# A change to a kernel

A Trainium2 kernel in Tile for eight cores. Each change is traced through the code before it is run; then its result is given, and at the end why.

## The inputs

From the reference program:

~~~python
D_MODEL = 1024
BATCH = 1
SEQ = 512
DEPTH = 2
GRID_W = 64
CTX_LEN = 256
MIX_WIDTH = D_MODEL
RET_WIDTH = MIX_WIDTH // 2
RET_HEADS = 8
RET_HEAD_DIM = RET_WIDTH // RET_HEADS
FOURIER_WIDTH = MIX_WIDTH // 4
FOURIER_GROUPS = 4
CONV_WIDTH = MIX_WIDTH // 4
CONV_GROUPS = 4
CHUNK = 128
ROPE_BASE = 10000.0
FFN_HIDDEN = ((8 * D_MODEL // 3 + 127) // 128) * 128
EPS = 1e-6
Q0 = 0
K0 = Q0 + RET_WIDTH
V0 = K0 + RET_WIDTH
G0 = V0 + RET_WIDTH
F0 = G0 + RET_WIDTH
CB0 = F0 + FOURIER_WIDTH
CC0 = CB0 + CONV_WIDTH
CH0 = CC0 + CONV_WIDTH
IN_WIDTH = CH0 + CONV_WIDTH
kernel_name = 'hybrid_retention_fourier_shortconv_dit'
_drawn_inputs = setup_float32
def setup_float32(seed: int = 0) -> dict:
    key = jax.random.key(0)
    ks = jax.random.split(key, 14)
    f32 = jnp.float32
    def nrm(k, shape, scale):
        return jax.random.normal(k, shape, f32) * scale
    base = np.log(2.0 ** (5.0 + np.arange(RET_HEADS)) - 1.0).astype(np.float32)
    return {
        'x': nrm(ks[0], (BATCH, SEQ, D_MODEL), 1.0),
        'c': nrm(ks[1], (BATCH, D_MODEL), 1.0),
        'ctx': nrm(ks[2], (BATCH, CTX_LEN, D_MODEL), 1.0),
        'c_ctx': nrm(ks[3], (D_MODEL,), 1.0),
        'w_mod': nrm(ks[4], (DEPTH, D_MODEL, 6 * D_MODEL), D_MODEL ** -0.5),
        'b_mod': nrm(ks[5], (DEPTH, 6 * D_MODEL), 0.02),
        'w_in': nrm(ks[6], (DEPTH, D_MODEL, IN_WIDTH), D_MODEL ** -0.5),
        'ret_decay_logit': jnp.asarray(base) + nrm(ks[7], (DEPTH, 2, RET_HEADS), 0.1),
        'mix_conv_w': nrm(ks[8], (DEPTH, 3, CONV_WIDTH), 3 ** -0.5),
        'w_out': nrm(ks[9], (DEPTH, MIX_WIDTH, D_MODEL), MIX_WIDTH ** -0.5),
        'ffn_w_up': nrm(ks[10], (DEPTH, D_MODEL, 2 * FFN_HIDDEN), D_MODEL ** -0.5),
        'ffn_conv_w': nrm(ks[11], (DEPTH, 3, 2 * FFN_HIDDEN), 3 ** -0.5),
        'ffn_w_down': nrm(ks[12], (DEPTH, FFN_HIDDEN, D_MODEL), FFN_HIDDEN ** -0.5),
        'final_norm_g': 1.0 + nrm(ks[13], (D_MODEL,), 0.05),
    }
def setup_float32(seed=0):
    import zlib
    import numpy as np
    out = dict(_drawn_inputs(seed))
    spreads = {}
    factors = {}
    for name, (base, spread) in spreads.items():
        noise = np.random.default_rng([zlib.crc32(name.encode()), seed]).standard_normal(out[name].shape)
        drawn = base * np.exp(spread * noise) if base else spread * noise
        out[name] = __import__('jax').numpy.asarray(drawn.astype(out[name].dtype))
    for name, factor in factors.items():
        out[name] = (out[name] * factor).astype(out[name].dtype)
    return out
def setup_inputs():
    return {k: jnp.asarray(v).astype(jnp.bfloat16) for k, v in setup_float32(0).items()}
~~~

## The kernel

This version passes the check below.

~~~python
import numpy as np
import ml_dtypes
import concourse.bass as bass
from concourse import mybir
F32 = mybir.dt.float32
BF = mybir.dt.bfloat16
ALU = mybir.AluOpType
ACTF = mybir.ActivationFunctionType
AXES = ("core_a", "core_b", "hbm")
GROUPS = [list(range(8))]
EPS = 1e-6
HP = 352
PS = (128, 128, 96)
def input_shard_spec():
    return {
        "c": (None, AXES),
        "c_ctx": (AXES,),
        "w_mod": (None, AXES, None),
        "ret_decay_logit": (None, None, AXES),
        "mix_conv_w": (None, None, AXES),
        "ffn_w_down": (None, AXES, None),
    }
def _bf(a):
    return np.ascontiguousarray(a.astype(ml_dtypes.bfloat16))
def _tables():
    tau = np.arange(256)[:, None].astype(np.float64)
    s = np.arange(256)[None, :].astype(np.float64)
    ae = 2 * np.pi * tau * (2 * s) / 512
    ao = 2 * np.pi * tau * (2 * s + 1) / 512
    dft = np.stack([np.cos(ae), -np.sin(ae), np.cos(ao), -np.sin(ao)], axis=1)
    dft = dft.reshape(2, 128, 4, 256).transpose(1, 0, 2, 3)
    c = np.arange(64)[:, None].astype(np.float64)
    ch = np.zeros((8, 64, 64))
    for r in range(8):
        cp = (r % 2) * 32 + np.arange(32)[None, :]
        ch[r, :, :32] = np.cos(2 * np.pi * c * cp / 64) / 8
        ch[r, :, 32:] = np.sin(2 * np.pi * c * cp / 64) / 8
    t = np.arange(512)
    freq = 10000.0 ** (-np.arange(16) / 16.0)
    ang = np.concatenate([(t // 64)[:, None] * freq, (t % 64)[:, None] * freq], axis=1).T
    cos = np.tile(np.cos(ang), (4, 1))
    sin = np.concatenate([-np.sin(ang), np.sin(ang)] * 2, axis=0)
    rope = np.stack([cos, sin], axis=1)
    perm = np.zeros((128, 128))
    for m in range(128):
        b, d = divmod(m, 64)
        perm[b * 64 + (d + 32) % 64, m] = 1.0
    misc = np.concatenate([np.eye(128), perm], axis=1)
    return _bf(dft), _bf(ch), _bf(rope), _bf(misc)
def kernel(tc, ins, outs):
    nc = tc.nc
    out = outs[0]
    dft_np, ch_np, rope_np, misc_np = _tables()
    dft_d = nc.inline_tensor(dft_np, name="dft_tab")
    ch_d = nc.inline_tensor(ch_np, name="ch_tab")
    rope_d = nc.inline_tensor(rope_np, name="rope_tab")
    misc_d = nc.inline_tensor(misc_np, name="misc_tab")
    pid = nc.sync.partition_id()
    import contextlib
    from concourse.mybir import EngineType as ET
    with contextlib.ExitStack() as es:
        es.enter_context(tc.manual_schedule(engines={ET.PE, ET.DVE, ET.Activation, ET.SP}))
        W = es.enter_context(tc.sbuf_pool(name="w", bufs=1))
        X = es.enter_context(tc.sbuf_pool(name="xch", bufs=1))
        T = es.enter_context(tc.sbuf_pool(name="tmp", bufs=2))
        PM = es.enter_context(tc.psum_pool(name="pm", bufs=4))
        PA = es.enter_context(tc.psum_pool(name="pa", bufs=2))
        PT = es.enter_context(tc.psum_pool(name="pt", bufs=1))
        PJ = es.enter_context(tc.psum_pool(name="pj", bufs=1))
        dma = nc.sync.dma_start
        V = nc.vector
        misc = W.tile([128, 256], BF, name="misc")
        cc_raw = W.tile([128, 2], BF, name="cc_raw")
        xnat = W.tile([128, 1024], BF, name="xnat")
        wmc = {}
        def load_wm(l, c):
            t = X.tile([128, 2048], BF, name=f"wm{l}{c}", tag="wm", bufs=3)
            dma(out=t[:], in_=ins["w_mod"][l, :, c * 2048:(c + 1) * 2048])
            wmc[l, c] = t
        brow = W.tile([96, 128], BF, name="brow")
        dl = W.tile([128, 4], BF, name="dl")
        cwrow = W.tile([6, 2, HP], BF, name="cwrow")
        grow = W.tile([8, 128], BF, name="grow")
        mcw = W.tile([128, 6], BF, name="mcw")
        rope = W.tile([128, 2, 512], BF, name="rope")
        dft = W.tile([128, 2, 4, 256], BF, name="dft")
        chd = W.tile([64, 64], BF, name="chd")
        wi = [W.tile([128, 8, 224], BF, name=f"wi{l}") for l in range(2)]
        wv = [W.tile([128, 8, 192], BF, name=f"wv{l}") for l in range(2)]
        wf = [W.tile([128, 8, 64], BF, name=f"wf{l}") for l in range(2)]
        wo = [W.tile([128, 1024], BF, name=f"wo{l}") for l in range(2)]
        wu = [W.tile([128, 8, 2, HP], BF, name=f"wu{l}") for l in range(2)]
        wd = [W.tile([128, 3, 1024], BF, name=f"wd{l}") for l in range(2)]
        def load_wi(l):
            src = ins["w_in"][l].rearrange("(k p) n -> p k n", p=128)
            dma(out=wf[l][:], in_=src[:, :, bass.ds((pid // 2) * 64 + 2048, 64)])
            for (w_, o, n, base) in ((wi, 0, 64, 0), (wi, 64, 64, 512), (wv, 0, 64, 1024), (wv, 128, 64, 1536)):
                dma(out=w_[l][:, :, o:o + n], in_=src[:, :, bass.ds(pid * 64 + base, n)])
            for (o, base) in ((192, 2304), (128, 2560), (160, 2816)):
                dma(out=wi[l][:, :, o:o + 32], in_=src[:, :, bass.ds(pid * 32 + base, 32)])
        def load_wo(l):
            dma(out=wo[l][0:64, :], in_=ins["w_out"][l, bass.ds(pid * 64, 64), :])
            dma(out=wo[l][96:128, :], in_=ins["w_out"][l, bass.ds(pid * 32 + 512, 32), :])
            dma(out=wo[l][64:96, :], in_=ins["w_out"][l, bass.ds(pid * 32 + 768, 32), :])
        def load_ffn(l, part):
            src = ins["ffn_w_up"][l].rearrange("(k p) n -> p k n", p=128)
            for k in range(0, 8, 4) if part == 0 else ():
                dma(out=wu[l][:, k:k + 4, 0, :], in_=src[:, k:k + 4, bass.ds(pid * HP, HP)])
                dma(out=wu[l][:, k:k + 4, 1, :], in_=src[:, k:k + 4, bass.ds(pid * HP + 2816, HP)])
            for k in range(3) if part else ():
                dma(out=wd[l][:PS[k], k, :], in_=ins["ffn_w_down"][l, 128 * k:128 * k + PS[k], :])
        nc.scalar.dma_start(out=cc_raw[:, 0:1], in_=ins["c"].rearrange("o p -> p o"))
        nc.scalar.dma_start(out=cc_raw[:, 1:2], in_=ins["c_ctx"].rearrange("(p o) -> p o", o=1))
        dma(out=xnat[0:32, :], in_=ins["ctx"][0, bass.ds(pid * 32, 32), :])
        dma(out=xnat[32:64, :], in_=ins["x"][0, bass.ds(pid * 32, 32), :])
        dma(out=xnat[64:96, :], in_=ins["x"][0, bass.ds(pid * 32 + 256, 32), :])
        load_wm(0, 0)
        dma(out=misc[:], in_=misc_d[:, :])
        dma(out=brow[:], in_=ins["b_mod"].rearrange("l (t c) -> (l t) c", c=128))
        dma(out=dl[:], in_=ins["ret_decay_logit"].rearrange("l d o -> o (l d)").broadcast_to([128, 4]))
        dma(out=chd[:], in_=ch_d[bass.ds(pid, 1), :, :].rearrange("o a b -> (o a) b"))
        load_wi(0)
        dma(out=mcw[0:32, :], in_=ins["mix_conv_w"].rearrange("l t c -> c (l t)"))
        ident = misc[:, 0:128]
        perm = misc[:, 128:256]
        def ag(dst, src, pat, stream):
            with tc.collective(replica_groups=GROUPS, shared_outs=[dst], sems=1, stream=stream) as cc:
                (r,) = cc.sems
                inc = cc.remote_dma_broadcast_einops(dst, src, remote_sem=r, repeat=pat)
                cc.wait_inc(r, inc, acquire=[dst])
        def ag2(dst, src, stream):
            with tc.collective(replica_groups=GROUPS, shared_outs=[dst[:]], sems=1, stream=stream) as cc:
                (r,) = cc.sems
                inc = cc.remote_dma_broadcast_einops(dst[:], src, remote_sem=r, repeat="R (p f) c -> S (R p) f c",
                                                     sizes={"f": 2})
                cc.wait_inc(r, inc, acquire=[dst[:]])
        def a2a(dst, src, stream):
            with tc.collective(replica_groups=GROUPS, shared_outs=[dst], sems=1, stream=stream) as cc:
                (r,) = cc.sems
                inc = cc.remote_dma_broadcast_einops(dst, src, remote_sem=r, rearrange="R p S f -> S p R f")
                cc.wait_inc(r, inc, acquire=[dst])
        BN = "CAB"
        I32 = mybir.dt.int32
        C0, C1, C2 = 0.63541677, -0.04858394, 0.00166861
        SV = float(np.sqrt(C2 * 2.0 ** -64))
        QA = C1 * 2.0 ** -64 / SV
        QB = C0 * 2.0 ** -64
        def neg_rsqrt(src, n, rows=128):
            xe = T.tile([rows, n], F32, name="rq_x", tag=f"rq_x{n}")
            t = T.tile([rows, n], F32, name="rq_t", tag=f"rq_t{n}")
            w = T.tile([rows, n], F32, name="rq_w", tag=f"rq_w{n}")
            r = T.tile([rows, n], F32, name="rq_r", tag=f"rq_r{n}", bufs=3)
            V.tensor_scalar(out=xe[:], in0=src, scalar1=EPS, scalar2=None, op0=ALU.add)
            V.tensor_scalar(out=t[:].bitcast(I32), in0=xe[:].bitcast(I32), scalar1=1, scalar2=-1,
                            op0=ALU.logical_shift_right, op1=ALU.bitwise_xor)
            V.scalar_tensor_tensor(out=w[:], in0=t[:], scalar=2.0 ** -64, in1=t[:], op0=ALU.mult, op1=ALU.mult)
            V.scalar_tensor_tensor(out=w[:], in0=w[:], scalar=SV * 2.0 ** -64, in1=xe[:], op0=ALU.mult, op1=ALU.mult)
            V.scalar_tensor_tensor(out=w[:], in0=w[:], scalar=QA, in1=w[:], op0=ALU.add, op1=ALU.mult)
            V.scalar_tensor_tensor(out=r[:], in0=w[:], scalar=QB, in1=t[:], op0=ALU.add, op1=ALU.mult)
            return r
        ones = W.tile([128, 128], BF, name="ones")
        V.memset(ones[:], 1.0 / 1024)
        lnb = W.tile([128, 1], F32, name="lnb")
        V.memset(lnb[:], float(np.log(0.125)))
        warm_ = W.tile([128, 512], BF, name="warm")
        V.memset(warm_[:], 0.0)
        dmy = W.tile([128, 1], F32, name="dmy")
        nc.scalar.activation(dmy[:], lnb[:], ACTF.Silu)
        cs = W.tile([128, 2], BF, name="cs")
        nc.scalar.activation(cs[:], cc_raw[:], ACTF.Silu)
        pj = PJ.tile([128, 512], F32, name="pj")
        def warm(n):
            for _ in range(n):
                nc.tensor.matmul(pj[:], lhsT=warm_[:, 0:128], rhs=warm_[:], start=True, stop=True)
        nb = W.tile([128, 96], F32, name="nb")
        mod = [W.tile([128, 48, 2], F32, name=f"mod{l}") for l in range(2)]
        mrc = {}
        def mods_send(l, t0, t1, stream):
            n = t1 - t0
            pm_ = PT.tile([128, n, 2], F32, name="pmod", tag="pt")
            for j in range(n):
                nc.tensor.matmul(pm_[:, j, :], lhsT=wmc[l, (t0 + j) // 16][:, ((t0 + j) % 16) * 128:((t0 + j) % 16 + 1) * 128],
                                 rhs=cs[:], start=True, stop=True)
            snd = X.tile([128, n * 2], F32, name=f"ms{l}_{t0}")
            rcv = X.tile([128, 8, n * 2], F32, name=f"mr{n}", tag="mr")
            V.tensor_copy(snd[:], pm_[:].rearrange("p a b -> p (a b)"))
            ag(rcv[:], snd[:], "R p f -> S p R f", stream)
            mrc[l, t0] = rcv
        def mods_recv(l, t0, t1):
            n = t1 - t0
            m = mod[l][:, t0:t1, :]
            V.tensor_reduce(out=m.rearrange("p a b -> p (a b)"), in_=mrc[l, t0][:].rearrange("p r f -> p f r"),
                            axis=mybir.AxisListType.X, op=ALU.add)
            V.tensor_tensor(out=m, in0=nb[:, l * 48 + t0:l * 48 + t1].unsqueeze(2).to_broadcast([128, n, 2]), in1=m,
                            op=ALU.subtract)
        sqn = T.tile([96, 1024], F32, name="sqn", bufs=1)
        msn = T.tile([96, 1], F32, name="msn", bufs=1)
        nc.scalar.activation(sqn[:], xnat[0:96, :], ACTF.Square, scale=1.0 / 32, accum_out=msn[:])
        rn = neg_rsqrt(msn[:], 1, 96)
        xh = T.tile([96, 1024], BF, name="xh", bufs=1)
        V.tensor_scalar(out=xh[:], in0=xnat[0:96, :], scalar1=rn[:], scalar2=None, op0=ALU.mult)
        mods_send(0, 0, 16, "M")
        def bt(ap):
            return ap.unsqueeze(2).to_broadcast([128, 8, 32])
        def bk(ap):
            return ap.unsqueeze(1).to_broadcast([128, 8, 32])
        ptx = PM.tile([128, 8, 96], BF, name="ptx", tag="mm")
        for k in range(8):
            nc.tensor.transpose(ptx[:, k, :], xh[:, k * 128:(k + 1) * 128], ident[0:96, 0:96])
        xg = []
        for b in range(3):
            hs = X.tile([128, 8, 32], BF, name=f"hs{b}")
            if b == 1:
                nc.scalar.copy(hs[:], ptx[:, :, 32 * b:32 * b + 32])
            else:
                V.tensor_copy(hs[:], ptx[:, :, 32 * b:32 * b + 32])
            hb = X.tile([128, 8, 8, 32], BF, name=f"h{b}")
            ag(hb[:], hs[:], "R p a b -> S p R a b", BN[b])
            xg.append(hb)
        xall = W.tile([128, 3, 8, 32], F32, name="xall")
        xr = [xall[:, b] for b in range(3)]
        xrp = {}
        def load_xr_pe():
            p = PM.tile([128, 8, 96], BF, name="ptr", tag="mm")
            for k in range(8):
                nc.tensor.transpose(p[:, k, :], xnat[0:96, k * 128:(k + 1) * 128], ident[0:96, 0:96])
            xrp[0] = p
        def load_xr_out():
            V.tensor_copy(xall[:].rearrange("p b k t -> p k b t"), xrp[0][:].rearrange("p k (b t) -> p k b t", b=3))
        z = W.tile([128, 4], F32, name="dz")
        za = W.tile([128, 4], F32, name="dza")
        ld = W.tile([128, 4], F32, name="ld")
        V.tensor_scalar(out=z[:], in0=dl[:], scalar1=0.0, scalar2=None, op0=ALU.min)
        V.scalar_tensor_tensor(out=za[:], in0=z[:], scalar=2.0, in1=dl[:], op0=ALU.mult, op1=ALU.subtract)
        nc.scalar.activation(za[:], za[:], ACTF.Exp)
        nc.scalar.activation(za[:], za[:], ACTF.Ln, bias=1.0)
        nl = W.tile([128, 4], F32, name="nl")
        eb_ = W.tile([128, 4], F32, name="eb_")
        def decay_scalars():
            V.tensor_tensor(out=ld[:], in0=z[:], in1=za[:], op=ALU.subtract)
            V.tensor_scalar(out=nl[:], in0=ld[:], scalar1=-1.0, scalar2=None, op0=ALU.mult)
            for l in range(2):
                V.tensor_scalar(out=eb_[:, 2 * l:2 * l + 1], in0=ld[:, 2 * l:2 * l + 1], scalar1=512.0,
                                scalar2=lnb[:], op0=ALU.mult, op1=ALU.add)
                V.tensor_scalar(out=eb_[:, 2 * l + 1:2 * l + 2], in0=ld[:, 2 * l + 1:2 * l + 2], scalar1=256.0,
                                scalar2=lnb[:], op0=ALU.mult, op1=ALU.add)
        pb = PT.tile([128, 96], BF, name="pb", tag="pt")
        nc.tensor.transpose(pb[:], brow[:], ident[0:96, 0:96])
        V.tensor_scalar(out=nb[:], in0=pb[:], scalar1=-1.0, scalar2=None, op0=ALU.mult)
        nbv = nb[:].rearrange("p (l s t) -> p l s t", l=2, s=6)
        for s_ in (1, 4):
            V.tensor_scalar(out=nbv[:, :, s_, :], in0=nbv[:, :, s_, :], scalar1=-1.0, scalar2=None, op0=ALU.add)
        NU = 896
        dif = X.tile([128, NU], F32, name="dif")
        nc.gpsimd.iota(dif[:], pattern=[[1, NU]], base=-384, channel_multiplier=-1,
                       allow_small_or_imprecise_dtypes=True)
        Gm = [W.tile([128, NU], BF, name=f"G{l}") for l in range(2)]
        Gc = [W.tile([128, 640], BF, name=f"Gc{l}") for l in range(2)]
        def mask_a(l):
            a = X.tile([128, NU], F32, name="ma", tag="wm", bufs=3)
            nc.scalar.activation(a[:], dif[:], ACTF.Copy, scale=ld[:, 2 * l:2 * l + 1])
            return a
        def mask_e(l):
            lf, nlb = ld[:, 2 * l:2 * l + 1], nl[:, 2 * l + 1:2 * l + 2]
            e1 = X.tile([128, 640], F32, name="e1")
            e2 = X.tile([128, 640], F32, name="e2")
            nc.scalar.activation(e1[:], dif[:, 0:640], ACTF.Exp, bias=eb_[:, 2 * l:2 * l + 1], scale=lf)
            nc.scalar.activation(e2[:], dif[:, 0:640], ACTF.Exp, bias=eb_[:, 2 * l + 1:2 * l + 2], scale=nlb)
            nc.gpsimd.tensor_tensor(out=Gc[l][:], in0=e1[:], in1=e2[:], op=ALU.add)
        def mask_min(l, a):
            V.scalar_tensor_tensor(out=a[:], in0=dif[:], scalar=nl[:, 2 * l + 1:2 * l + 2], in1=a[:],
                                   op0=ALU.mult, op1=ALU.min)
        def mask_fin(l, a):
            nc.scalar.activation(Gm[l][:], a[:], ACTF.Exp, bias=lnb[:])
            V.scalar_tensor_tensor(out=Gm[l][:, 384:512], in0=ident, scalar=0.125, in1=Gm[l][:, 384:512],
                                   op0=ALU.mult, op1=ALU.add)
        wfT_, = [{}]
        def prep_wi_a(l):
            wfT = T.tile([64, 8, 128], BF, name="wfT", bufs=1)
            p1 = PM.tile([64, 8, 128], BF, name="pwf", tag="mm")
            for k in range(8):
                nc.tensor.transpose(p1[:, k, :], wf[l][:, k, :], ident)
            V.tensor_copy(wfT[:], p1[:])
            wfT_[l] = wfT
        def prep_wi_b(l):
            p2 = PM.tile([128, 8, 64], F32, name="mm", tag="mm")
            for k in range(8):
                nc.tensor.matmul(p2[:, k, :], lhsT=wfT_[l][:, k, :], rhs=chd[:], start=True, stop=True)
            V.tensor_copy(wv[l][:, :, 64:128], p2[:])
        hbuf = {}
        psh = W.tile([128, 8, 2], F32, name="psh")
        def modulate(b, na=0, np_=0):
            s = 0 if b > 0 else 1
            hm = X.tile([128, 8, 256], BF, name=f"hm{b}", tag=f"rc{b}")
            for k in range(8):
                o_ = hm[:, k, :].rearrange("p (r t) -> p r t", r=8)
                sc_ = mod[0][:, 8 + k, s:s + 1]
                if k >= 8 - na:
                    nc.scalar.activation(o_, xg[b][:, :, k, :], ACTF.Identity, bias=psh[:, k, s:s + 1], scale=sc_)
                else:
                    eng = nc.gpsimd if k >= 8 - na - np_ else V
                    eng.tensor_scalar(out=o_, in0=xg[b][:, :, k, :], scalar1=sc_, scalar2=mod[0][:, k, s:s + 1],
                                      op0=ALU.mult, op1=ALU.subtract)
            hbuf[b] = hm[:].rearrange("p k t -> p k t")
        def gate(ap):
            V.memset(ap, 0.0)
        def loads0():
            gate(rope[0:1, 0, 0:1])
            dma(out=rope[:], in_=rope_d[:, :, :])
            load_wm(0, 1)
            load_wm(0, 2)
            cwsrc = ins["ffn_conv_w"].rearrange("l t c -> (l t) c")
            dma(out=cwrow[:, 0, :], in_=cwsrc[:, bass.ds(pid * HP, HP)])
            dma(out=cwrow[:, 1, :], in_=cwsrc[:, bass.ds(pid * HP + 2816, HP)])
            dma(out=dft[:], in_=dft_d[:, :, :, :])
            load_wo(0)
            load_ffn(0, 0)
            load_ffn(0, 1)
        mcwf = W.tile([128, 6], F32, name="mcwf")
        dg = W.tile([128, 6, 32], BF, name="dg")
        def prep_dg():
            nc.gpsimd.tensor_copy(mcwf[0:32, :], mcw[0:32, :])
            for j in range(6):
                nc.gpsimd.tensor_scalar(out=dg[0:32, j, :], in0=ident[0:32, 0:32], scalar1=mcwf[0:32, j:j + 1],
                                        scalar2=None, op0=ALU.mult)
        rbuf, upre = {}, {}
        def red(b, mod_sc=None):
            s = 0 if b > 0 else 1
            ps = PA.tile([128, 8, 32], F32, name="psum_r", tag="pa")
            rc = rbuf[b]
            for r in range(8):
                nc.tensor.matmul(ps[:].rearrange("p a b -> p (a b)"), lhsT=ident, rhs=rc[:, r, :],
                                 start=(r == 0), stop=(r == 7))
            V.tensor_tensor(out=xr[b], in0=xr[b], in1=ps[:], op=ALU.subtract)
            sq = T.tile([128, 8, 32], BF, name="sq", bufs=3)
            nc.scalar.activation(sq[:], xr[b], ACTF.Square)
            u = T.tile([128, 8, 32], F32, name="upre", bufs=3)
            nc.gpsimd.tensor_tensor(out=u[:], in0=xr[b], in1=bt(mod_sc(s)), op=ALU.mult)
            upre[b] = (sq, u)
        def sc_of(l, which):
            o = 24 * which + 8
            return lambda s: mod[l][:, o:o + 8, s]
        def stat(b):
            sq, u = upre[b]
            ps = PT.tile([128, 32], F32, name="pn", tag="pt")
            for k in range(8):
                nc.tensor.matmul(ps[:], lhsT=ones[:], rhs=sq[:, k, :], start=(k == 0), stop=(k == 7))
            return neg_rsqrt(ps[:], 32), u
        def nrm(b, l, which):
            s = 0 if b > 0 else 1
            rs, u = stat(b)
            h1 = T.tile([128, 8, 32], F32, name="h1")
            hs = X.tile([128, 32, 8] if which == 0 else [128, 8, 32], BF, name=f"hs{b}")
            hv = hs[:].rearrange("p t k -> p k t") if which == 0 else hs[:]
            V.tensor_tensor(out=h1[:], in0=u[:], in1=bk(rs[:]), op=ALU.mult)
            o = 24 * which
            V.tensor_tensor(out=hv, in0=h1[:], in1=bt(mod[l][:, o:o + 8, s]), op=ALU.subtract)
            if which == 0:
                hb = X.tile([128, 8, 32, 8], BF, name=f"h{b}")
                hbuf[b] = hb[:].rearrange("p r t k -> p k (r t)")
            else:
                hb = X.tile([128, 8, 8, 32], BF, name=f"h{b}")
                hbuf[b] = hb[:].rearrange("p r k t -> p k r t")
            ag(hb[:], hs[:], "R p a b -> S p R a b", BN[b])
        def proj_send(b, l, goff, lhs_fn, rhs_fn, nk):
            s = 0 if b > 0 else 1
            snd = X.tile([128, 8, 8, 32], BF, name=f"sd{b}")
            pss = []
            kg = [range(nk)] if nk < 3 else [range(nk - 1), [nk - 1]]
            for g, ks in enumerate(kg):
                for d in range(0, 8, 2):
                    if g == 0:
                        pss.append(PM.tile([128, 2, 256], F32, name="mm", tag="mm"))
                    ps = pss[d // 2]
                    for i in range(2):
                        for k in ks:
                            nc.tensor.matmul(ps[:, i, :], lhsT=lhs_fn(k, d + i), rhs=rhs_fn(k),
                                             start=(k == 0 and (nk == 1 or i == 0)),
                                             stop=(k == nk - 1 and (nk == 1 or i == 1)))
                    if g == len(kg) - 1:
                        for i in range(2):
                            o_ = snd[:, :, d + i, :]
                            i_ = ps[:, i, :].rearrange("p (s t) -> p s t", s=8)
                            g_ = mod[l][:, goff + d + i, s:s + 1]
                            if d // 2 % 2:
                                V.tensor_scalar(out=o_, in0=i_, scalar1=g_, scalar2=None, op0=ALU.mult)
                            else:
                                nc.scalar.activation(o_, i_, ACTF.Copy, scale=g_)
            rc = X.tile([128, 8, 256], BF, name=f"rc{b}")
            a2a(rc[:], snd[:].rearrange("p s d t -> p s (d t)"), BN[b])
            rbuf[b] = rc
        NB = (256, 512)
        qT = [W.tile([64, n], BF, name=f"qT{i}") for i, n in enumerate(NB)]
        kT = W.tile([64, 768], BF, name="kT")
        vf = W.tile([128, 6, 192], BF, name="vf")
        sg = W.tile([128, 6, 64], BF, name="sg")
        ccb = W.tile([96, 768], BF, name="ccb")
        zp = [W.tile([32, n + 2], BF, name=f"zp{i}") for i, n in enumerate(NB)]
        for i, n in enumerate(NB):
            nc.gpsimd.memset(zp[i][:, 0:1], 0.0)
            nc.gpsimd.memset(zp[i][:, n + 1:n + 2], 0.0)
        y = [W.tile([128, n], BF, name=f"y{i}") for i, n in enumerate(NB)]
        def hk(b, k):
            return hbuf[b][:, k]
        def inproj_a(b, l, kv_only=False):
            c0 = 256 * b
            ps = PM.tile([128, 256], F32, name="mm", tag="mm")
            for k in range(8):
                nc.tensor.matmul(ps[:], lhsT=wi[l][:, k, 0:128], rhs=hk(b, k), start=(k == 0), stop=(k == 7))
            if b == 0:
                if not kv_only:
                    nc.scalar.copy(qT[0][:, :], ps[0:64, :])
                nc.scalar.copy(kT[:, 0:256], ps[64:128, :])
            else:
                x0 = 256 * (b - 1)
                qk = T.tile([128, 256], BF, name="qk")
                nc.scalar.copy(qk[:], ps[:])
            if not kv_only:
                pc = PM.tile([96, 256], F32, name="mm", tag="mm")
                for k in range(8):
                    nc.tensor.matmul(pc[:], lhsT=wi[l][:, k, 128:224], rhs=hk(b, k), start=(k == 0), stop=(k == 7))
            if b > 0:
                pr = PA.tile([128, 256], F32, name="prope", tag="pa")
                nc.tensor.matmul(pr[:], lhsT=perm, rhs=qk[:], start=True, stop=True)
                ra = T.tile([128, 256], BF, name="ra")
                rb = T.tile([128, 256], BF, name="rb")
                V.tensor_tensor(out=ra[:], in0=qk[:], in1=rope[:, 0, x0:x0 + 256], op=ALU.mult)
                V.tensor_tensor(out=rb[:], in0=pr[:], in1=rope[:, 1, x0:x0 + 256], op=ALU.mult)
                V.tensor_tensor(out=qT[1][:, x0:x0 + 256], in0=ra[0:64, :], in1=rb[0:64, :], op=ALU.add)
                V.tensor_tensor(out=kT[:, c0:c0 + 256], in0=ra[64:128, :], in1=rb[64:128, :], op=ALU.add)
            if not kv_only:
                nc.scalar.copy(ccb[0:32, c0:c0 + 256], pc[0:32, :])
                nc.scalar.copy(ccb[64:96, c0:c0 + 256], pc[64:96, :])
                i, z0 = (0, 0) if b == 0 else (1, 256 * (b - 1))
                V.tensor_tensor(out=zp[i][:, 1 + z0:1 + z0 + 256], in0=pc[32:64, :],
                                in1=ccb[0:32, c0:c0 + 256], op=ALU.mult)
        def inproj_b(b, l, kv_only=False):
            nv = 64 if kv_only else 192
            pv = PM.tile([128, 2, 192], F32, name="mm", tag="mm")
            for j in range(2):
                for k in range(8):
                    nc.tensor.matmul(pv[:, j, 0:nv], lhsT=hbuf[b][:, k, 128 * j:128 * j + 128], rhs=wv[l][:, k, 0:nv],
                                     start=(k == 0), stop=(k == 7))
            V.tensor_copy(vf[:, 2 * b:2 * b + 2, 0:nv], pv[:, :, 0:nv])
        def inproj(b, l, kv_only=False):
            inproj_a(b, l, kv_only)
            inproj_b(b, l, kv_only)
        def gates(i):
            t0, nt = ((0, 2), (2, 4))[i]
            nc.scalar.activation(sg[:, t0:t0 + nt, :], vf[:, t0:t0 + nt, 128:192], ACTF.Silu)
        sts = {}
        def score(i, l, j, pool=False):
            n = NB[i]
            ps = PM.tile([128, n], F32, name="mm", tag="mm")
            nc.tensor.matmul(ps[:], lhsT=kT[:, 128 * j:128 * j + 128], rhs=qT[i][:, :], start=True, stop=True)
            jt = j if i == 0 else j - 2
            if i == 1 and j < 2:
                g = Gc[l][:, 128 - 128 * j:128 - 128 * j + n]
            else:
                g = Gm[l][:, 384 - 128 * jt:384 - 128 * jt + n]
            st = T.tile([128, n], BF, name="st", tag=f"st{i}", bufs=6 if i else 2)
            if pool:
                sr = T.tile([128, n], BF, name="sr")
                nc.scalar.copy(sr[:], ps[:])
                nc.gpsimd.tensor_tensor(out=st[:], in0=sr[:], in1=g, op=ALU.mult)
            else:
                V.tensor_tensor(out=st[:], in0=ps[:], in1=g, op=ALU.mult)
            sts[i, j] = st
        po_, pg_, rr_ = {}, {}, {}
        def ov(i, tiles, first, last):
            nt = NB[i] // 128
            if first:
                po_[i] = PA.tile([128, nt, 64], F32, name="po", tag="pa")
            po = po_[i]
            for jj, j in enumerate(tiles):
                for t in range(nt):
                    nc.tensor.matmul(po[:, t, :], lhsT=sts[i, j][:, 128 * t:128 * t + 128], rhs=vf[:, j, 0:64],
                                     start=(first and jj == 0 and t == 0),
                                     stop=(last and jj == len(tiles) - 1 and t == nt - 1))
        def head_norm(i):
            nt = NB[i] // 128
            t0 = 0 if i == 0 else 2
            po = po_[i]
            osq = T.tile([128, nt, 64], F32, name="osq", tag=f"osq{i}", bufs=1)
            nc.scalar.activation(osq[:], po[:], ACTF.Square, scale=0.125)
            pg = T.tile([128, nt, 64], BF, name="pg", tag=f"pg{i}", bufs=1)
            V.tensor_tensor(out=pg[:], in0=po[:], in1=sg[:, t0:t0 + nt, :], op=ALU.mult)
            ms = T.tile([128, nt], F32, name="ms", tag=f"ms{i}")
            V.tensor_reduce(out=ms[:], in_=osq[:], axis=mybir.AxisListType.X, op=ALU.add)
            rr = neg_rsqrt(ms[:], nt)
            yn = T.tile([128, nt, 64], BF, name="yn", tag=f"yn{i}", bufs=1)
            V.tensor_tensor(out=yn[:], in0=pg[:], in1=rr[:].unsqueeze(2).to_broadcast([128, nt, 64]), op=ALU.mult)
            rr_[i] = yn
        def head_out(i):
            nt = NB[i] // 128
            py = PM.tile([64, nt, 128], BF, name="mm", tag="mm")
            for t in range(nt):
                nc.tensor.transpose(py[:, t, :], rr_[i][:, t, :], ident)
            nc.scalar.mul(y[i][0:64, :], py[:].rearrange("p a b -> p (a b)"), -1.0)
        def mconv(i, l):
            n = NB[i]
            c0 = 0 if i == 0 else 256
            pc = PA.tile([128, n], F32, name="pcv", tag="pa")
            for t in range(3):
                nc.tensor.matmul(pc[64:96, :], lhsT=dg[0:32, 3 * l + t, :], rhs=zp[i][:, t:t + n],
                                 start=(t == 0), stop=(t == 2), tile_position=(0, 64))
            return pc
        def mconv_out(i, pc):
            n = NB[i]
            c0 = 0 if i == 0 else 256
            V.tensor_tensor(out=y[i][64:96, :], in0=pc[64:96, :], in1=ccb[64:96, c0:c0 + n], op=ALU.mult)
        def four(i):
            if i == 0:
                pf = PT.tile([128, 256], F32, name="pf", tag="pt")
                for k in range(4):
                    kt, cs_ = divmod(k, 2)
                    nc.tensor.matmul(pf[96:128, :], lhsT=vf[:, kt, 64 + 32 * cs_:96 + 32 * cs_], rhs=dft[:, kt, cs_, :],
                                     start=(k == 0), stop=(k == 3), tile_position=(0, 96))
                nc.scalar.mul(y[0][96:128, :], pf[96:128, :], 1.0 / 16)
            else:
                fs = T.tile([128, 2, 2, 64], BF, name="fs", bufs=1)
                nc.gpsimd.tensor_tensor(out=fs[:, 0], in0=vf[:, 2:4, 64:128], in1=vf[:, 4:6, 64:128], op=ALU.add)
                nc.gpsimd.tensor_tensor(out=fs[:, 1], in0=vf[:, 2:4, 64:128], in1=vf[:, 4:6, 64:128], op=ALU.subtract)
                pf = PT.tile([128, 2, 256], F32, name="pf", tag="pt")
                for eo in range(2):
                    for k in range(4):
                        kt, cs_ = divmod(k, 2)
                        nc.tensor.matmul(pf[96:128, eo, :], lhsT=fs[:, eo, kt, 32 * cs_:32 * cs_ + 32],
                                         rhs=dft[:, kt, 2 * eo + cs_, :], start=(k == 0), stop=(k == 3),
                                         tile_position=(0, 96))
                nc.scalar.mul(y[1][96:128, :].rearrange("p (s e) -> p e s", e=2), pf[96:128, :, :], 512.0 ** -0.5)
        def wout(b, l):
            i, z0 = (0, 0) if b == 0 else (1, 256 * (b - 1))
            proj_send(b, l, 16, lambda k, d: wo[l][:, d * 128:d * 128 + 128], lambda k: y[i][:, z0:z0 + 256], 1)
        cw = W.tile([128, 3, 2, 6], F32, name="cw")
        dcv = W.tile([96, 2, 3, 96], BF, name="dcv")
        def prep_dcv():
            for l in range(2):
                for t in range(3):
                    nc.gpsimd.tensor_scalar(out=dcv[:, l, t, :], in0=ident[:96, :96],
                                            scalar1=cw[:96, 2, 1, 3 * l + t:3 * l + t + 1], scalar2=None, op0=ALU.mult)
        def prep_cw():
            for k in range(3):
                pc = PT.tile([128, 2, 6], BF, name="pcw", tag="pt")
                for v in range(2):
                    nc.tensor.transpose(pc[:PS[k], v, :], cwrow[:, v, 128 * k:128 * k + PS[k]], ident[0:6, 0:6])
                V.tensor_copy(cw[:PS[k], k], pc[:PS[k]])
        ub = [W.tile([128, 3, 2, n + 2], BF, name=f"ub{i}") for i, n in enumerate(NB)]
        for i, n in enumerate(NB):
            nc.gpsimd.memset(ub[i][:, :, :, 0:1], 0.0)
            nc.gpsimd.memset(ub[i][:, :, :, n + 1:n + 2], 0.0)
        aT = [W.tile([128, 3, n], BF, name=f"aT{i}") for i, n in enumerate(NB)]
        def up(b, l, p):
            i, z0 = (0, 0) if b == 0 else (1, 256 * (b - 1))
            m = PS[p]
            ps = PM.tile([128, 2, 256], F32, name="mm", tag="mm")
            for v in range(2):
                for k in range(8):
                    nc.tensor.matmul(ps[:m, v, :], lhsT=wu[l][:, k, v, 128 * p:128 * p + m], rhs=hk(b, k),
                                     start=(k == 0), stop=(k == 7))
            nc.scalar.copy(ub[i][:m, p, :, 1 + z0:1 + z0 + 256], ps[:m])
        def fconv(b, l, p):
            i = 0 if b == 0 else 1
            t0, t1 = ((0, 256), (0, 255), (255, 512))[b]
            n = t1 - t0
            m = PS[p]
            cv = T.tile([128, 2, 258], BF, name="cv")
            sl = T.tile([128, 258], BF, name="sl")
            vs = (0,) if p == 2 else (1, 0)
            if p == 2:
                pg = PA.tile([128, 257], F32, name="pgc", tag="pa")
                for t in range(3):
                    nc.tensor.matmul(pg[:m, 0:n], lhsT=dcv[:m, l, t, 0:m], rhs=ub[i][:m, p, 1, t0 + t:t1 + t],
                                     start=(t == 0), stop=(t == 2))
            for t in (1, 0, 2):
                for v in vs:
                    u_ = ub[i][:m, p, v, t0 + t:t1 + t]
                    c_ = cw[:m, p, v, 3 * l + t:3 * l + t + 1]
                    if t == 1:
                        V.tensor_scalar(out=cv[:m, v, 0:n], in0=u_, scalar1=c_, scalar2=None, op0=ALU.mult)
                    else:
                        V.scalar_tensor_tensor(out=cv[:m, v, 0:n], in0=u_, scalar=c_, in1=cv[:m, v, 0:n],
                                               op0=ALU.mult, op1=ALU.add)
            nc.scalar.activation(sl[:m, 0:n], pg[:m, 0:n] if p == 2 else cv[:m, 1, 0:n], ACTF.Silu)
            V.tensor_tensor(out=aT[i][:m, p, t0:t1], in0=cv[:m, 0, 0:n], in1=sl[:m, 0:n], op=ALU.mult)
        def down(b, l):
            i, z0 = (0, 0) if b == 0 else (1, 256 * (b - 1))
            proj_send(b, l, 40, lambda k, d: wd[l][:PS[k], k, d * 128:d * 128 + 128],
                      lambda k: aT[i][:PS[k], k, z0:z0 + 256], 3)
        prep_wi_a(0)
        prep_wi_b(0)
        warm(6)
        mods_recv(0, 0, 16)
        V.tensor_scalar(out=psh[:], in0=mod[0][:, 0:8, :], scalar1=-1.0, scalar2=None, op0=ALU.mult)
        decay_scalars()
        a0 = mask_a(0)
        mask_e(0)
        modulate(0)
        loads0()
        modulate(1)
        mask_min(0, a0)
        inproj(0, 0)
        modulate(2, 3, 2)
        inproj(1, 0)
        prep_dg()
        mask_fin(0, a0)
        mods_send(0, 16, 48, "M")
        inproj_a(2, 0)
        prep_cw()
        inproj_b(2, 0)
        gates(1)
        score(1, 0, 0, True)
        score(1, 0, 1, True)
        score(1, 0, 2)
        score(1, 0, 3)
        score(1, 0, 4)
        score(1, 0, 5)
        pcx = mconv(1, 0)
        four(1)
        ov(1, (2, 3), True, False)
        ov(1, (0, 1, 4, 5), False, True)
        mods_recv(0, 16, 48)
        head_norm(1)
        mconv_out(1, pcx)
        load_xr_pe()
        gates(0)
        score(0, 0, 0)
        score(0, 0, 1)
        warm(4)
        head_out(1)
        load_xr_out()
        ov(0, (0, 1), True, True)
        wout(1, 0)
        pcc = mconv(0, 0)
        four(0)
        head_norm(0)
        wout(2, 0)
        mconv_out(0, pcc)
        prep_dcv()
        head_out(0)
        warm(1)
        red(1, sc_of(0, 1))
        wout(0, 0)
        a1 = mask_a(1)
        nrm(1, 0, 1)
        warm(2)
        red(2, sc_of(0, 1))
        mask_e(1)
        warm(3)
        nrm(2, 0, 1)
        warm(1)
        mask_min(1, a1)
        mask_fin(1, a1)
        def ffn_chain(units, l, hooks=None):
            prev = None
            for n_, u in enumerate(units):
                up(u[0], l, u[1])
                if prev:
                    fconv(prev[0], l, prev[1])
                prev = u
                for f in (hooks or {}).get(n_, ()):
                    f()
            fconv(prev[0], l, prev[1])
        def loads1():
            gate(wi[1][0:1, 0, 0:1])
            gate(wf[1][0:1, 0, 0:1])
            for h in range(3):
                load_wm(1, h)
            load_wi(1)
            load_wo(1)
            load_ffn(1, 0)
            load_ffn(1, 1)
            dma(out=grow[:], in_=ins["final_norm_g"].rearrange("(t c) -> t c", c=128))
        AB = [(b, p) for b in (1, 2) for p in range(3)]
        ffn_chain(AB, 0, {0: (loads1, lambda: red(0, sc_of(0, 1))), 1: (lambda: nrm(0, 0, 1),)})
        mods_send(1, 0, 48, "M")
        down(1, 0)
        prep_wi_a(1)
        mods_recv(1, 0, 48)
        down(2, 0)
        red(1, sc_of(1, 0))
        prep_wi_b(1)
        up(0, 0, 0)
        nrm(1, 1, 0)
        red(2, sc_of(1, 0))
        fconv(0, 0, 0)
        up(0, 0, 1)
        nrm(2, 1, 0)
        up(0, 0, 2)
        fconv(0, 0, 1)
        fconv(0, 0, 2)
        down(0, 0)
        inproj_a(1, 1)
        red(0, sc_of(1, 0))
        inproj_b(1, 1)
        nrm(0, 1, 0)
        inproj(2, 1)
        gates(1)
        score(1, 1, 2, True)
        score(1, 1, 3, True)
        score(1, 1, 4)
        score(1, 1, 5)
        inproj(0, 1, kv_only=True)
        ov(1, (4, 5, 2, 3), True, False)
        score(1, 1, 0)
        score(1, 1, 1)
        pcx = mconv(1, 1)
        ov(1, (0, 1), False, True)
        head_norm(1)
        four(1)
        mconv_out(1, pcx)
        warm(4)
        head_out(1)
        wout(1, 1)
        wout(2, 1)
        warm(3)
        red(1, sc_of(1, 1))
        warm(3)
        nrm(1, 1, 1)
        red(2, sc_of(1, 1))
        warm(3)
        nrm(2, 1, 1)
        gT = W.tile([128, 8], F32, name="gT")
        pgt = PT.tile([128, 8], BF, name="pg", tag="pt")
        nc.tensor.transpose(pgt[:], grow[:], ident[0:8, 0:8])
        V.tensor_scalar(out=gT[:], in0=pgt[:], scalar1=-1.0, scalar2=None, op0=ALU.mult)
        warm(2)
        ffn_chain(AB, 1)
        down(1, 1)
        down(2, 1)
        def red_out(b):
            ps = PA.tile([128, 8, 32], F32, name="psum_r", tag="pa")
            for r in range(8):
                nc.tensor.matmul(ps[:].rearrange("p a b -> p (a b)"), lhsT=ident, rhs=rbuf[b][:, r, :],
                                 start=(r == 0), stop=(r == 7))
            V.tensor_tensor(out=xr[b], in0=xr[b], in1=ps[:], op=ALU.subtract)
            sq = T.tile([128, 8, 32], BF, name="sq", bufs=3)
            nc.scalar.activation(sq[:], xr[b], ACTF.Square)
            u = T.tile([128, 8, 32], BF, name="uo")
            V.tensor_tensor(out=u[:], in0=xr[b], in1=bt(gT[:, :]), op=ALU.mult)
            return sq, u
        def stat_out(b, sq, u):
            ps = PT.tile([32, 1], F32, name="pn", tag="pt")
            for k in range(8):
                nc.tensor.matmul(ps[:], lhsT=sq[:, k, :], rhs=ones[:, 0:1], start=(k == 0), stop=(k == 7))
            pfs = []
            for h in range(2):
                pf = PM.tile([32, 4, 128], BF, name="pfo", tag="mm")
                for k in range(4):
                    nc.tensor.transpose(pf[:, k, :], u[:, 4 * h + k, :], ident)
                pfs.append(pf)
            return pfs, neg_rsqrt(ps[:], 1, 32)
        so = {}
        for b in (1, 2):
            so[b] = red_out(b)
            pfs, rs = stat_out(b, *so[b])
            r0 = 256 * (b - 1)
            for h in range(2):
                fn = X.tile([32, 512], BF, name=f"fn{b}{h}", tag=f"sd{h}")
                src = pfs[h][:].rearrange("p a b -> p (a b)")
                if h == 0:
                    V.tensor_scalar(out=fn[:], in0=src, scalar1=rs[:], scalar2=None, op0=ALU.mult)
                else:
                    nc.scalar.activation(fn[:], src, ACTF.Copy, scale=rs[:])
                fr = X.tile([128, 2, 512], BF, name=f"fr{b}{h}", tag="wm", bufs=3)
                ag2(fr, fn[:], f"{BN[b]}{h}")
                dma(out=out[0, r0:r0 + 256, 512 * h:512 * h + 512].rearrange("(p f) d -> p f d", f=2), in_=fr[:])
~~~

## The check

Each version is built for the chip and then run in the instruction-level simulator with its race detector on. The run must end, and the outputs must be finite and agree with the reference within bounds. A version can fail by a data race, a semaphore race, a deadlock, NaN or inf, wrong values, a read of memory that it has not written, or a refusal by the build. The simulator fills memory that was never written with NaN and refuses most reads of bytes that still belong to an earlier tile. Tile gives a tile its slot at its first write; tiles of one tag take their slots in the order in which the code first writes them, while other ready work may be reordered; a deadlock over slots is found when the kernel is built.

## Change 1, to the kernel above

~~~diff
--- before.py
+++ after.py
@@ -533,12 +533,12 @@
             i, z0 = (0, 0) if b == 0 else (1, 256 * (b - 1))
             proj_send(b, l, 16, lambda k, d: wo[l][:, d * 128:d * 128 + 128], lambda k: y[i][:, z0:z0 + 256], 1)
         cw = W.tile([128, 3, 2, 6], F32, name="cw")
-        dcv = W.tile([96, 2, 3, 96], BF, name="dcv")
-        def prep_dcv():
-            for l in range(2):
+        dcv = W.tile([128, 2, 2, 3, 128], BF, name="dcv")
+        def prep_dcv(l):
+            for p in (1, 2):
                 for t in range(3):
-                    nc.gpsimd.tensor_scalar(out=dcv[:, l, t, :], in0=ident[:96, :96],
-                                            scalar1=cw[:96, 2, 1, 3 * l + t:3 * l + t + 1], scalar2=None, op0=ALU.mult)
+                    V.tensor_scalar(out=dcv[:PS[p], l, p - 1, t, 0:PS[p]], in0=ident[:PS[p], :PS[p]],
+                                    scalar1=cw[:PS[p], p, 1, 3 * l + t:3 * l + t + 1], scalar2=None, op0=ALU.mult)
         def prep_cw():
             for k in range(3):
                 pc = PT.tile([128, 2, 6], BF, name="pcw", tag="pt")
@@ -566,11 +566,11 @@
             m = PS[p]
             cv = T.tile([128, 2, 258], BF, name="cv")
             sl = T.tile([128, 258], BF, name="sl")
-            vs = (0,) if p == 2 else (1, 0)
-            if p == 2:
+            vs = (0,) if p else (1, 0)
+            if p:
                 pg = PA.tile([128, 257], F32, name="pgc", tag="pa")
                 for t in range(3):
-                    nc.tensor.matmul(pg[:m, 0:n], lhsT=dcv[:m, l, t, 0:m], rhs=ub[i][:m, p, 1, t0 + t:t1 + t],
+                    nc.tensor.matmul(pg[:m, 0:n], lhsT=dcv[:m, l, p - 1, t, 0:m], rhs=ub[i][:m, p, 1, t0 + t:t1 + t],
                                      start=(t == 0), stop=(t == 2))
             for t in (1, 0, 2):
                 for v in vs:
@@ -581,7 +581,7 @@
                     else:
                         V.scalar_tensor_tensor(out=cv[:m, v, 0:n], in0=u_, scalar=c_, in1=cv[:m, v, 0:n],
                                                op0=ALU.mult, op1=ALU.add)
-            nc.scalar.activation(sl[:m, 0:n], pg[:m, 0:n] if p == 2 else cv[:m, 1, 0:n], ACTF.Silu)
+            nc.scalar.activation(sl[:m, 0:n], pg[:m, 0:n] if p else cv[:m, 1, 0:n], ACTF.Silu)
             V.tensor_tensor(out=aT[i][:m, p, t0:t1], in0=cv[:m, 0, 0:n], in1=sl[:m, 0:n], op=ALU.mult)
         def down(b, l):
             i, z0 = (0, 0) if b == 0 else (1, 256 * (b - 1))
@@ -605,9 +605,7 @@
         prep_dg()
         mask_fin(0, a0)
         mods_send(0, 16, 48, "M")
-        inproj_a(2, 0)
-        prep_cw()
-        inproj_b(2, 0)
+        inproj(2, 0)
         gates(1)
         score(1, 0, 0, True)
         score(1, 0, 1, True)
@@ -616,39 +614,37 @@
         score(1, 0, 4)
         score(1, 0, 5)
         pcx = mconv(1, 0)
-        four(1)
         ov(1, (2, 3), True, False)
         ov(1, (0, 1, 4, 5), False, True)
         mods_recv(0, 16, 48)
         head_norm(1)
+        four(1)
         mconv_out(1, pcx)
         load_xr_pe()
         gates(0)
+        warm(5)
+        head_out(1)
+        load_xr_out()
+        wout(1, 0)
+        prep_cw()
+        wout(2, 0)
         score(0, 0, 0)
         score(0, 0, 1)
+        four(0)
+        red(1, sc_of(0, 1))
+        warm(2)
+        nrm(1, 0, 1)
+        a1 = mask_a(1)
+        red(2, sc_of(0, 1))
         warm(4)
-        head_out(1)
-        load_xr_out()
+        nrm(2, 0, 1)
         ov(0, (0, 1), True, True)
-        wout(1, 0)
         pcc = mconv(0, 0)
-        four(0)
+        mconv_out(0, pcc)
+        prep_dcv(0)
         head_norm(0)
-        wout(2, 0)
-        mconv_out(0, pcc)
-        prep_dcv()
-        head_out(0)
-        warm(1)
-        red(1, sc_of(0, 1))
-        wout(0, 0)
-        a1 = mask_a(1)
-        nrm(1, 0, 1)
-        warm(2)
-        red(2, sc_of(0, 1))
         mask_e(1)
-        warm(3)
-        nrm(2, 0, 1)
-        warm(1)
+        warm(4)
         mask_min(1, a1)
         mask_fin(1, a1)
         def ffn_chain(units, l, hooks=None):
@@ -672,7 +668,8 @@
             load_ffn(1, 1)
             dma(out=grow[:], in_=ins["final_norm_g"].rearrange("(t c) -> t c", c=128))
         AB = [(b, p) for b in (1, 2) for p in range(3)]
-        ffn_chain(AB, 0, {0: (loads1, lambda: red(0, sc_of(0, 1))), 1: (lambda: nrm(0, 0, 1),)})
+        ffn_chain(AB, 0, {0: (loads1, lambda: head_out(0)), 1: (lambda: wout(0, 0),),
+                          3: (lambda: red(0, sc_of(0, 1)),), 4: (lambda: nrm(0, 0, 1),)})
         mods_send(1, 0, 48, "M")
         down(1, 0)
         prep_wi_a(1)
@@ -690,6 +687,7 @@
         fconv(0, 0, 1)
         fconv(0, 0, 2)
         down(0, 0)
+        prep_dcv(1)
         inproj_a(1, 1)
         red(0, sc_of(1, 0))
         inproj_b(1, 1)
@@ -701,11 +699,11 @@
         score(1, 1, 4)
         score(1, 1, 5)
         inproj(0, 1, kv_only=True)
-        ov(1, (4, 5, 2, 3), True, False)
         score(1, 1, 0)
         score(1, 1, 1)
+        ov(1, (4, 5, 2, 3), True, False)
+        ov(1, (0, 1), False, True)
         pcx = mconv(1, 1)
-        ov(1, (0, 1), False, True)
         head_norm(1)
         four(1)
         mconv_out(1, pcx)
@@ -718,13 +716,13 @@
         warm(3)
         nrm(1, 1, 1)
         red(2, sc_of(1, 1))
-        warm(3)
+        warm(4)
         nrm(2, 1, 1)
         gT = W.tile([128, 8], F32, name="gT")
         pgt = PT.tile([128, 8], BF, name="pg", tag="pt")
         nc.tensor.transpose(pgt[:], grow[:], ident[0:8, 0:8])
         V.tensor_scalar(out=gT[:], in0=pgt[:], scalar1=-1.0, scalar2=None, op0=ALU.mult)
-        warm(2)
+        warm(4)
         ffn_chain(AB, 1)
         down(1, 1)
         down(2, 1)
@@ -755,13 +753,10 @@
             so[b] = red_out(b)
             pfs, rs = stat_out(b, *so[b])
             r0 = 256 * (b - 1)
-            for h in range(2):
-                fn = X.tile([32, 512], BF, name=f"fn{b}{h}", tag=f"sd{h}")
-                src = pfs[h][:].rearrange("p a b -> p (a b)")
-                if h == 0:
-                    V.tensor_scalar(out=fn[:], in0=src, scalar1=rs[:], scalar2=None, op0=ALU.mult)
-                else:
-                    nc.scalar.activation(fn[:], src, ACTF.Copy, scale=rs[:])
-                fr = X.tile([128, 2, 512], BF, name=f"fr{b}{h}", tag="wm", bufs=3)
-                ag2(fr, fn[:], f"{BN[b]}{h}")
-                dma(out=out[0, r0:r0 + 256, 512 * h:512 * h + 512].rearrange("(p f) d -> p f d", f=2), in_=fr[:])
+            fn = X.tile([32, 1024], BF, name=f"fn{b}", tag=f"sd{b}")
+            V.tensor_scalar(out=fn[:, 0:512], in0=pfs[0][:].rearrange("p a b -> p (a b)"), scalar1=rs[:], scalar2=None,
+                            op0=ALU.mult)
+            nc.scalar.activation(fn[:, 512:1024], pfs[1][:].rearrange("p a b -> p (a b)"), ACTF.Copy, scale=rs[:])
+            fr = X.tile([128, 2, 1024], BF, name=f"fr{b}", tag="wm", bufs=3)
+            ag2(fr, fn[:], BN[b])
+            dma(out=out[0, r0:r0 + 256, :].rearrange("(p f) d -> p f d", f=2), in_=fr[:])
~~~

### Trace

1. The diff, hunk by hunk.
 - `dcv` grows to `[128, 2, 2, 3, 128]`. `prep_dcv(l)` moves from gpsimd to `V` and covers p = 1 and 2.
 - `fconv` takes the PE path (`pgc`, tag "pa") for p = 1 as well, and `vs` becomes `(0,)` there.
 - In layer 0, `prep_cw` (tag "pt") moves behind `wout(1, 0)`, `four(1)` behind `head_norm(1)`, and the context work (`score(0..)`, `four(0)`, `ov(0)`, `mconv(0)`, `head_norm(0)`) behind `wout(2, 0)`, partly behind `nrm(2, 0, 1)`.
 - `head_out(0)`, `wout(0, 0)`, `red(0)` and `nrm(0)` become FFN hooks 0, 1, 3 and 4.
 - `prep_dcv(1)` follows `down(0, 0)`.
 - In layer 1, `ov(1, ...)` follows scores 0 and 1, and `mconv` follows both `ov` calls.
 - `warm` counts change. They write only `pj`.
 - The output uses one `fn` `[32, 1024]` in tag `sd{b}`, one `fr` `[128, 2, 1024]` in tag "wm", and stream `BN[b]`.

2. Does the larger `dcv` fit? It takes 2·2·3·128·2 = 3072 B per partition against 1152, a growth of 1920 B. Summing the tiles gives about 105,472 B for W (with the new `dcv`). X comes to 63,232 B: wm 12,288, ms 768, mr 3072, hs 1536, h 12,288, dif 3584, e 5120, rc 12,288, sd 12,288. T comes to about 37,100 B. The total is near 205,800 B. The Trainium skill's SBUF page gives about 208 KiB usable, which is 212,992 B, so roughly 7 KiB remain. `fn` needs 2048 B in an `sd` slot of 4096 B. `fr` needs 2·1024·2 = 4096 B in a "wm" slot of 2048·2 = 4096 B. No tag grows.

3. Is every byte of `dcv` that a matmul reads written first? The reader takes `dcv[:m, l, p - 1, t, 0:m]`: 128×128 for p = 1, 96×96 for p = 2. The writer's loop fills `dcv[:PS[p], l, p - 1, t, 0:PS[p]]` for the same p and t = 0, 1, 2. `prep_dcv(0)` precedes the first `ffn_chain`, and `prep_dcv(1)` precedes layer 1's. Its scalar `cw[:PS[p], p, 1, ...]` comes from `V.tensor_copy(cw[:PS[k], k], pc[:PS[k]])` in `prep_cw`, issued earlier on the same path. The operands are bf16 SBUF, an fp32 `[P,1]` pointer and bf16 SBUF, all from partition 0, which VectorE takes. The ranges match exactly.

4. The new PE convolution for p = 1: b = 1 has t0, t1 = 0, 255, so tap 2 reads columns 2..256 of `ub[1]`. `up(1, l, 1)` wrote columns 1..256, and column 0 comes from the memset. b = 2 has 255..512, n = 257, and tap 2 ends at column 513, the memset pad. `pgc` holds 257 fp32, 1028 B, inside one bank; `start` on t = 0 and `stop` on t = 2 frame one group. With `vs = (0,)`, `cv[:, 1]` is neither written nor read, because `sl` comes from `pg` under `if p`. The diagonal weights are bf16 values of a `cw` whose values are already bf16, so no accuracy is lost.

5. Could the two "pa" slots block? PE, DVE, ACT and SP run in program order, so trouble needs a tile's last reader to come after the first write of the second following "pa" tile. Layer 0: `pcx`, po1, then `red(1)`. `head_norm(1)` and `mconv_out(1, pcx)` both come before `red(1)`. Next are `red(1)`, `red(2)` (each read by its own subtract), po0, pcv0. `mconv_out(0, pcc)` and `head_norm(0)` precede the first `pgc`. In the chain, fconv(1,1), fconv(1,2), red(0), fconv(2,1), fconv(2,2) each read their tile at once. Layer 1: po, then `pcx`, both read before `red(1, sc_of(1, 1))`. No cycle arises.

6. "pt" has one slot and "mm" four. `four(1)` ends in its `nc.scalar.mul`; `prep_cw` goes transpose, copy three times; `four(0)` then writes and is read; then the `pn` tiles. Each reader is issued directly. In "mm", `ptr` waits for `load_xr_out`; only `head_out(1)`'s `py` lies between, so two of four are held. In layer 1 the six st1 slots hold scores 2, 3, 4, 5, 0, 1 exactly, all before `ov` frees any: six tiles for `bufs=6`, and layer 0's six were consumed by its `ov`. This closes without slack.

7. Do the moved consumers still see layer 0 data? `wout(1, 0)` needs all of `y[1]`: rows 0:64 from `head_out(1)`, 64:96 from `mconv_out(1, pcx)`, 96:128 from `four(1)`, all above it. `wout(0, 0)` at hook 1 needs `four(0)`, `mconv_out(0, pcc)` and `head_out(0)`, the last at hook 0. `vf`, `kT` and `ccb` get layer 1 values only after `down(0, 0)`, and `qT[0]` and `zp[0]` get none. `yn0` survives from `head_norm(0)` to hook 0, and its tag has no other tile in between, so no write waits for its slot. `load_xr_out` precedes `red(1)`. `red(0)` at hook 3 follows `wout(0, 0)`'s `rbuf[0]`, and `nrm(0, 0, 1)` at hook 4 sets `hbuf[0]` before `up(0, 0, 0)`. Every producer comes first.

8. The "wm" order: wm00 s0, a0 s1, wm01 s2, wm02 s0, a1 s1, wm10 s2, wm11 s0, wm12 s1, fr1 s2, fr2 s0. wm12 waits for `mask_fin(1, a1)`, issued before `ffn_chain`, so SP cannot block on later work.

9. Does reusing streams "A" and "B" for the output mix increments? Those streams already alternate `a2a` and `ag`, each with its own `sems=1` collective and acquire; the order on stream A stays `down(1, 1)`, then `ag2`, the same on all cores. `fn` in `sd1` replaces the `snd` of `down(1, 1)`, the same tag reuse as wout to down. Stream C keeps wout(0), nrm(0), down(0).

10. Output indexing: in `"R (p f) c -> S (R p) f c"` with f = 2, p = 16, token R·32 + 2p + f lands at partition 16R + p, and the store `"(p f) d -> p f d"` sends it to row 2(16R + p) + f. Columns 0:512 come from `pfs[0]`, 512:1024 from `pfs[1]`. The halves of `fn` are written by different engines on disjoint bytes. Correct.

11. In layer 1, `ov(1, (4, 5, 2, 3), True, False)` and `ov(1, (0, 1), False, True)` now run back to back on one bank; `start` falls only on the first matmul and clears the bank's bits, so later slices overwrite and then add. Accumulation holds.

12. No fault was found. The riskiest new access is fconv's p = 1 read of `dcv`, closed by the `for p in (1, 2)` writes in `prep_dcv`. The stream reuse for `ag2` is the least visible part. The expected result is a pass.

Verdict before the run: it passes the check (chance of passing: 86 in 100).

### Result

The version passed the check.

## Why change 1 passed

A near version deadlocked:

~~~text
concourse.bass_interp.DeadlockException: Deadlock detected!
Tile psum_r_822 (needed by I-823, InstMatmult from kernel.py::332) is waiting for a slot of tag 'pa' of pool 'pa' (bufs=2); all of that tag's slots are held by pcv_761, po_785.
Tile wm12_929 (needed by I-930, InstDMACopy from kernel.py::78) is waiting for a slot of tag 'wm' of pool 'xch' (bufs=3); all of that tag's slots are held by ma_820, wm10_925, wm11_927.
If the tiles on a line above must be live at the same time, raise bufs= for their tag or give some of them another tag.
Core 0, ins I-824, InstMatmult from kernel.py::332 deadlocked waiting for instruction I-823, InstMatmult from kernel.py::332 to start in instruction I-824
[cut]
~~~

From that version to this one:

~~~diff
--- before.py
+++ after.py
@@ -631,15 +631,15 @@
         score(0, 0, 0)
         score(0, 0, 1)
-        pcc = mconv(0, 0)
         four(0)
         red(1, sc_of(0, 1))
-        ov(0, (0, 1), True, True)
         warm(2)
         nrm(1, 0, 1)
         a1 = mask_a(1)
         red(2, sc_of(0, 1))
-        mconv_out(0, pcc)
         warm(4)
         nrm(2, 0, 1)
+        ov(0, (0, 1), True, True)
+        pcc = mconv(0, 0)
+        mconv_out(0, pcc)
         prep_dcv(0)
         head_norm(0)
~~~

The pass turns on tag `"pa"`, which has two slots under manual program order. A `"pa"` tile gets its slot at its first write. When both slots are held, that write cannot start until one of the two tiles holding them has had its last reader, so that reader must not stand later on an engine queue that itself waits for the new tile.

In the near version `pcc = mconv(0, 0)` and `ov(0, (0, 1), True, True)` both ran before `red(2, sc_of(0, 1))`. `pcv_761` and `po_785` therefore held both slots when the matmul of `psum_r_822` needed one. That tile is `red(2)`'s, since it comes just after `ma_820`. The readers that would free them, `mconv_out(0, pcc)` and `head_norm(0)`, came later in program order, behind `red(2)`'s own `V.tensor_tensor` subtract on the DVE, which waits for that matmul. Hence the cycle.

The second line follows from it: `ma_820` is released only after `mask_min(1, a1)` and `mask_fin(1, a1)`, and `mask_min` stands on the same stuck DVE, so `wm12_929` has no slot.

In this version `ov(0, ...)` and `mconv(0, 0)` follow `nrm(2, 0, 1)`. The two `psum_r` tiles are read by their own subtracts, and `mconv_out(0, pcc)` and `head_norm(0)` run before the first `pgc`. The message names the tag, tiles and holders; the queue order comes from the code.

On a chip. No chip run of this version is shown, and a pass in the simulator leaves that open.

The trace in hindsight. Step 5 decided it: it gives the layer 0 order as `red(1)`, `red(2)`, po0, pcv0 and checks that each `"pa"` tile's readers come before the second following tile, which is exactly the rule the near version breaks. Step 8 follows the `"wm"` order to `wm12`, the other tile in the message, and finds it waits only on `mask_fin(1, a1)`, issued earlier. Recounted: `dcv` 3072 B against 1152 B, growth 1920 B; X 63,232 B; six `st1` tiles for six slots; `fr` 4096 B in a 4096 B slot. The run settles the doubt about the full `st1` tag in step 6, and the one about stream reuse in step 9 for the simulator only. No step rested on left-out lines.

To carry over. When matmul groups are moved past each other under manual program order, list the tiles of each two-slot PSUM tag in first-write order and check that the last reader of each is issued before the first write of the second tile after it.
